# A change to a kernel

A Trainium2 kernel in Tile. Each change is traced through the code before it is run; then its result is given, and at the end why.

## The inputs

From the reference program:

~~~python
D_MODEL = 1024
BATCH = 1
SEQ = 1024
DEPTH = 1
A_HEADS = D_MODEL // 128
A_HEAD_DIM = 64
A_WIDTH = A_HEADS * A_HEAD_DIM
A_PATTERNS = ((128, 1), (512, 4), (2048, 16))
BLK = 128
NEG = -1e30
B_HEADS = D_MODEL // 256
B_EXPAND = 128
B_HEAD_V = 128
B_WIDTH_K = B_HEADS * B_EXPAND
B_WIDTH = B_HEADS * B_HEAD_V
B_CHUNK = 64
FFN_HIDDEN = ((8 * D_MODEL // 3 + 255) // 256) * 256
PLE_DIM = 256
EPS = 1e-6
IN_SIZES = (A_WIDTH, A_WIDTH, A_WIDTH,
            B_WIDTH_K, B_WIDTH_K, B_WIDTH, B_WIDTH,
            D_MODEL, D_MODEL)
IN_TOTAL = sum(IN_SIZES)
IN_SPLITS = [int(s) for s in np.cumsum(IN_SIZES)[:-1]]
kernel_name = "hybrid_dilated_attn_hgrn2_gated_merge"
_first_inputs = setup_inputs
_narrow_inputs = setup_inputs
_drawn_inputs = setup_inputs
def setup_inputs(seed: int = 0) -> dict:
    key = jax.random.key(seed)
    ks = jax.random.split(key, 20)
    nrm = lambda k, shape, fan_in: jax.random.normal(k, shape, jnp.float32) * (fan_in ** -0.5)
    gain = lambda k, shape: 1.0 + 0.01 * jax.random.normal(k, shape, jnp.float32)
    return {
        "x": jax.random.normal(ks[0], (BATCH, SEQ, D_MODEL), jnp.float32),
        "p": jax.random.normal(ks[1], (DEPTH, BATCH, SEQ, PLE_DIM), jnp.float32),
        "norm_mix": gain(ks[2], (DEPTH, D_MODEL)),
        "w_in": nrm(ks[3], (DEPTH, D_MODEL, IN_TOTAL), D_MODEL),
        "hg_lb": 0.1 * jax.random.normal(ks[4], (DEPTH + 1, B_WIDTH_K), jnp.float32),
        "hg_norm": gain(ks[5], (DEPTH, B_HEAD_V)),
        "w_a_up": nrm(ks[6], (DEPTH, A_WIDTH, D_MODEL), A_WIDTH),
        "w_b_up": nrm(ks[7], (DEPTH, B_WIDTH, D_MODEL), B_WIDTH),
        "w_out": nrm(ks[8], (DEPTH, D_MODEL, D_MODEL), D_MODEL),
        "norm_ffn": gain(ks[9], (DEPTH, D_MODEL)),
        "w_gu": nrm(ks[10], (DEPTH, D_MODEL, 2 * FFN_HIDDEN), D_MODEL),
        "w_down": nrm(ks[11], (DEPTH, FFN_HIDDEN, D_MODEL), FFN_HIDDEN),
        "norm_ple": gain(ks[12], (DEPTH, D_MODEL)),
        "w_pe": nrm(ks[13], (DEPTH, PLE_DIM, D_MODEL), PLE_DIM),
        "w_pg": nrm(ks[14], (DEPTH, D_MODEL, D_MODEL), D_MODEL),
        "norm_final": gain(ks[15], (D_MODEL,)),
    }
def setup_inputs(seed=0):
    import zlib
    import numpy as np
    out = dict(_first_inputs(seed))
    spreads = {}
    factors = {}
    for name, (base, spread) in spreads.items():
        noise = np.random.default_rng([zlib.crc32(name.encode()), seed]).standard_normal(out[name].shape)
        drawn = base * np.exp(spread * noise) if base else spread * noise
        out[name] = __import__('jax').numpy.asarray(drawn.astype(out[name].dtype))
    for name, factor in factors.items():
        out[name] = (out[name] * factor).astype(out[name].dtype)
    return out
def setup_inputs(seed=0):
    out = dict(_narrow_inputs(seed))
    wider = {'norm_mix': 8.82, 'hg_norm': 12.0, 'norm_ffn': 9.75, 'norm_ple': 12.0, 'norm_final': 6.44}
    for name, times in wider.items():
        mean = out[name].mean()
        out[name] = (mean + times * (out[name] - mean)).astype(out[name].dtype)
    return out
def setup_inputs(seed=0):
    import zlib
    import numpy as np
    out = dict(_drawn_inputs(seed))
    spreads = {}
    factors = {'norm_ple': 3.035}
    for name, (base, spread) in spreads.items():
        noise = np.random.default_rng([zlib.crc32(name.encode()), seed]).standard_normal(out[name].shape)
        drawn = base * np.exp(spread * noise) if base else spread * noise
        out[name] = __import__('jax').numpy.asarray(drawn.astype(out[name].dtype))
    for name, factor in factors.items():
        out[name] = (out[name] * factor).astype(out[name].dtype)
    return out
~~~

## The kernel

This version passes the check below. Parts that the changes do not touch are left out, as marked.

~~~python
import math
from collections import deque
from contextlib import ExitStack
from itertools import chain, islice
import numpy as np
import concourse.bass as bass
import concourse.tile as tile
from concourse import mybir
from concourse._compat import with_exitstack
F32 = mybir.dt.float32
F32R = mybir.dt.float32r
U8 = mybir.dt.uint8
AF = mybir.ActivationFunctionType
ALU = mybir.AluOpType
PSUM = bass.MemoryType.PSUM
DRAM = bass.MemoryType.DRAM
P = 128
S = 1024
D = 1024
KD = D // P
NTOK = S // P
AW = 512
NPAIR = 4
HB = 4
FH = 2816
NF = FH // P
ORDER = (1, 5, 7, 2, 3, 4, 6)
DOWN_ORDER = (1, 5, 2, 6, 3, 7, 4)
NH = NF // 2
PARTS = ((0, 4), (4, 4), (8, 3))
WARM = 12
NSTART, NTOGETHER = 4, 3
LEAD, EVERY = (1, 1), (1, 2)
Y_ROW, Y_PV, Y_START = (0.4, 0.9), (0.6, 0.8), 0.5
SCALE_A, SCALE_B = 0.9, (1.6, 1.3, 1.3, 1.3, 1.0)
EPS = 1e-6
LEVELS = (1, 2, 4, 8, 16, 32, 64)
V_MIX, V_FFN, V_PLE, V_FIN, V_LB0, V_LB1, V_HGN = 0, 8, 16, 24, 32, 36, 40
NVEC = 41
class Ring:
    count = 0
    def __init__(self, pool, tags):
        self.pool, self.tags, self.n = pool, list(tags), 0
    def next(self, shape, dtype, name):
        tag = self.tags[self.n % len(self.tags)]
        self.n += 1
        Ring.count += 1
        return self.pool.tile(list(shape), dtype, tag=tag, name=f"{name}_{Ring.count}")
class Then:
    def __init__(self, first, n, rest):
        self.rings = [first] * n + [rest]
    def next(self, *args):
        return (self.rings.pop(0) if len(self.rings) > 1 else self.rings[0]).next(*args)
class Filler:
    def __init__(self):
        self.queue, self.credit = deque(), 0.0
    def add(self, gen):
        self.queue.append(gen)
        return gen
    def step(self):
        gen = self.queue[0]
        try:
            return next(gen)
        except StopIteration:
            self.queue.popleft()
            return 0.0
    def run(self, us):
        self.credit += us
        while self.queue and self.credit > 0:
            self.credit -= self.step()
        if not self.queue:
            self.credit = 0.0
    def finish(self, gen=None):
        while self.queue if gen is None else gen in self.queue:
            self.step()
    def along(self, steps, scale):
        for us in steps:
            self.run(us * scale)
def drain(gen):
    for _ in gen:
        pass
def beside(steps, prep):
    for us in steps:
        next(prep, None)
        yield us
    drain(prep)
@with_exitstack
def block_kernel(ctx: ExitStack, tc: tile.TileContext, a: dict, out: bass.AP):
    nc = tc.nc
    pe, dve, act, pool = nc.tensor, nc.vector, nc.scalar, nc.gpsimd
    cp = ctx.enter_context(tc.tile_pool(name="cp", bufs=1))
    sm = ctx.enter_context(tc.tile_pool(name="sm", bufs=8))
    sb = ctx.enter_context(tc.tile_pool(name="sb", bufs=1))
    ps = ctx.enter_context(tc.tile_pool(name="ps", bufs=1, space=PSUM))
    dr = ctx.enter_context(tc.tile_pool(name="dr", bufs=1, space=DRAM))
    def ring(ids):
        return Ring(sb, [f"s{i}" for i in ids])
    def half_ring(ids):
        return Ring(sb, [f"h{i}" for i in ids])
    def pring(*tags):
        return Ring(ps, tags)
    ident = cp.tile([P, P], F32, name="ident")
    ones = cp.tile([P, P], F32, name="ones")
    lmask = cp.tile([P, len(LEVELS), P // 2], U8, name="lmask")
    vec = cp.tile([P, NVEC], F32, name="vec")
    eps = cp.tile([P, 1], F32, name="eps")
    ones_r = cp.tile([P, P], F32R, name="ones_r")
    dve.memset(ones, 1.0)
    act.copy(ones_r, ones)
    dve.memset(eps, EPS)
    def f32(t):
        return t.bitcast(F32)
    RAW, HI, LO = ring(range(0, 3)), ring(range(3, 6)), ring([8, 6, 7])
    def weight(src, shape, hi_ring=None, lo_ring=None):
        raw = RAW.next(shape, F32, "wr")
        nc.sync.dma_start(raw, src)
        hi = (hi_ring or HI).next(shape, F32R, "wh")
        lo = (lo_ring or LO).next(shape, F32R, "wl")
        pool.tensor_scalar(hi, raw, 1.0, 0.0, ALU.mult, ALU.add)
        dve.tensor_sub(lo, raw, f32(hi))
        return hi, lo
    def weight_parts(src, shape):
        raw, hi, lo = RAW.next(shape, F32, "wr"), HI.next(shape, F32R, "wh"), LO.next(shape, F32R, "wl")
        def part(j):
            ks = slice(4 * j, 4 * j + 4)
            nc.sync.dma_start(raw[:, ks], src[:, ks])
            pool.tensor_scalar(hi[:, ks], raw[:, ks], 1.0, 0.0, ALU.mult, ALU.add)
            dve.tensor_sub(lo[:, ks], raw[:, ks], f32(hi)[:, ks])
        return (hi, lo), part
    def gemm_steps(dst, w, x, c0, n, ks, first=True, last=True):
        hi, lo = w
        for k in ks:
            xh, xl = x[k]
            pe.matmul(dst, hi[:, k, :], xh[:, c0 : c0 + n], start=first and k == ks[0], stop=False)
            pe.matmul(dst, hi[:, k, :], xl[:, c0 : c0 + n], start=False, stop=False)
            pe.matmul(dst, lo[:, k, :], xh[:, c0 : c0 + n], start=False, stop=last and k == ks[-1])
            yield 3 * 0.214 * n / 512
    def gemm(*args, **kw):
        drain(gemm_steps(*args, **kw))
    def newton(y, acc, tmp):
        dve.tensor_mul(tmp, y, y)
        dve.scalar_tensor_tensor(tmp, tmp, -0.5, acc, op0=ALU.mult, op1=ALU.mult)
        return dve.scalar_tensor_tensor(y, tmp, 1.5, y, op0=ALU.add, op1=ALU.mult)
    def rstd_rep(dst, sq, bank, inv, t1, t2, first=True):
        pe.matmul(bank, ones, sq, start=first, stop=True)
        act.activation(dst, bank, AF.Abs_reciprocal_sqrt, bias=eps, scale=inv)
        read = act.activation(t1, bank, AF.Identity, bias=eps, scale=inv)
        return read, newton(dst, t1, t2)
    def split(src, hr, lr):
        h, l = hr.next([P, S], F32R, "h"), lr.next([P, S], F32R, "l")
        act.copy(h, src)
        dve.tensor_sub(l, src, f32(h))
        return h, l
    def split_gain(src, gcol, hi, lo):
        act.activation(hi, src, AF.Identity, scale=vec[:, gcol : gcol + 1])
        dve.scalar_tensor_tensor(lo, src, vec[:, gcol : gcol + 1], f32(hi), op0=ALU.mult, op1=ALU.subtract)
    halves = c0, c1 = slice(0, 512), slice(512, 1024)
    def block(slots, src, eng=dve):
        t = slots.next([P, 2, 512], F32R, "B")
        act.copy(t[:, 0], src)
        eng.tensor_sub(t[:, 1], src, f32(t)[:, 0])
        return t[:, 0], t[:, 1]
    def right_b11(f, i, n, slots):
        return block(slots, f[i][:, c0])
    def right_t1(f, i, n, slots, eng=dve):
        dve.tensor_sub(f[i][:, c0], f[i][:, c1], f[i][:, c0])
        return block(slots, f[i][:, c0], eng)
    def right_t3(f, i, n, slots, eng=dve):
        pool.tensor_sub(f[i][:, c1], f[i + n][:, c1], f[i][:, c1])
        return block(slots, f[i][:, c1], eng)
    def right_b21(f, i, n, slots):
        return block(slots, f[i + n][:, c0])
    def right_b22(f, i, n, slots):
        return block(slots, f[i + n][:, c1])
    def right_t4(f, i, n, slots, t2=None, eng=dve):
        if t2 is None:
            t2 = f[i + n][:, c1]
            pool.tensor_sub(t2, t2, f[i][:, c0])
        dve.tensor_sub(f[i + n][:, c0], f[i + n][:, c0], t2)
        return block(slots, f[i + n][:, c0], eng)
    def right_t2(f, i, n, slots, t2=None, eng=dve):
        return block(slots, f[i + n][:, c1] if t2 is None else t2, eng)
    RIGHT = {1: right_b11, 5: right_t1, 7: right_t3, 2: right_b21, 3: right_b22, 4: right_t4, 6: right_t2}
    def product_part(dst, q, right, more, first, last):
        for k, (bh, bl) in enumerate(right):
            end = last and k == len(right) - 1
            pe.matmul(dst, q[:, 0, k], bh, start=first and not more and k == 0, stop=False, skip_group_check=more)
            pe.matmul(dst, q[:, 0, k], bl, start=False, stop=False, skip_group_check=more)
            pe.matmul(dst, q[:, 1, k], bh, start=False, stop=end, skip_group_check=more)
    def winograd(units, qr, sr, after=()):
        def lefts():
            for src0, src1, n in units:
                w0, w1 = RAW.next([P, 2 * n, P], F32, "w0"), RAW.next([P, 2 * n, P], F32, "w1")
                nc.sync.dma_start(w0, src0)
                nc.sync.dma_start(w1, src1)
                a11, a12, a21, a22 = w0[:, :n], w0[:, n:], w1[:, :n], w1[:, n:]
                s12, s34 = sr.next([P, 2, n, P], F32, "s12"), sr.next([P, 2, n, P], F32, "s34")
                s1, s2, s3, s4 = s12[:, 0], s12[:, 1], s34[:, 0], s34[:, 1]
                pool.tensor_add(s1, a21, a22)
                pool.tensor_sub(s3, a11, a21)
                pool.tensor_sub(s2, s1, a11)
                pool.tensor_sub(s4, a12, s2)
                left = {1: a11, 2: a12, 3: s4, 4: a22, 5: s1, 6: s2, 7: s3}
                for m in ORDER:
                    q = qr.next([P, 2, n, P], F32R, "q")
                    act.copy(q[:, 0], left[m])
                    dve.tensor_sub(q[:, 1], left[m], f32(q)[:, 0])
                    yield q
        left_gen, ahead, unit_gen = chain(lefts(), after), [], iter(enumerate(units))
        banks = (pring("b0", "b1", "b2", "ov"), pring("pt0", "pt1", "sp"))
        def lead():
            ahead.extend(islice(left_gen, len(qr.tags) - len(ahead)))
        def next_left():
            lead()
            return ahead.pop(0)
        def product(dst, n, right, more):
            product_part(dst, next_left(), right[:n], more, True, True)
        def unit(right, tr):
            i, (_, _, n) = next(unit_gen)
            if i % 2 == 0:
                b1, b2, b3, b4 = (banks[0].next([P, 512], F32, "u") for _ in range(4))
            else:
                b1, b2 = (banks[1].next([P, 512], F32, "u") for _ in range(2))
                b34 = banks[1].next([P, 2, 512], F32, "u")
                b3, b4 = b34[:, 0], b34[:, 1]
            m, v = tr.next([P, 2, 512], F32, "m"), tr.next([P, 2, 512], F32, "v")
            bank = {1: b1, 2: b1, 3: b4, 4: b3, 5: b4, 6: b2, 7: b3}
            kept = {1: m[:, 0], 5: m[:, 1]}
            m57, u = v[:, 0], v[:, 1]
            for j in ORDER:
                product(bank[j], n, right[j], j in (2, 3, 4))
                if j in kept:
                    act.copy(kept[j], bank[j])
                if j == 7:
                    dve.tensor_add(m57, b3, kept[5])
                if j == 6:
                    dve.tensor_add(u, b2, kept[1])
                yield j, {2: b1, 3: b4, 4: b3, 7: m57, 6: u}.get(j)
        return unit, next_left, lead
    H = ring(range(9, 25))
    SQ = ring([47])
    MS = pring("pt0")
    TMP = ring([37, 38])
    EV = half_ring([0, 1, 2])
    sg_dram = dr.tile([16, P, S], F32, name="sg_dram")
    def gate_row(j):
        return (j % 2) * 8 + j // 2
    XR, SQT = ring(range(25, 33)), ring([39, 40])
# ... lines 249 to 251 left out
    scratch = cp.tile([P, 1], F32, name="scratch")
    act.activation(scratch, eps, AF.Square)
    warm = MS.next([P, 512], F32, "warm")
    for _ in range(WARM):
        pe.matmul(warm[:, :P], ones, ones, start=True, stop=True)
    w_start = [weight_parts(a["w_in"][20 + t], [P, KD, P]) for t in range(NTOGETHER)]
    both = ps.tile([P, 2, 512], F32, tag="sp", name="start")
    banks = [ps.tile([P, 512], F32, tag=t, name=f"start_{t}") for t in ("b0", "b1", "b2", "ov")]
    banks = [banks[:2], banks[2:], [both[:, 0], both[:, 1]]]
    TB = {5: (33, 34, 35, 36), 7: (41, 42, 43, 44), 4: (25, 26, 27, 45), 6: (32, 29, 30, 48)}
    right = {j: [None] * 4 for j in TB}
    def start_rights(j, i):
        for k in {5: (i,), 7: (i + 4,)}.get(j, ()):
            act.activation(xr8[k], xr8[k], AF.Identity, scale=vec[:, V_MIX + k : V_MIX + k + 1])
        right[j][i] = RIGHT[j](xr8, i, 4, ring([TB[j][i]]))
    def latest(engine):
        return next(i for i in reversed(nc.cur_bb.bb.instructions) if i.engine == engine)
    for k in range(KD):
        xr = XR.next([P, S], F32, "xr")
        h, l = H.next([P, S], F32R, "xh"), H.next([P, S], F32R, "xl")
        for c, cs in enumerate(halves if k == 0 else [slice(0, S)]):
            nc.sync.dma_start(xr[:, cs], a["xT"][k][:, cs])
            if k == 0:
# ... lines 275 to 279 left out
            split_gain(xr[:, cs], V_MIX + k, h[:, cs], l[:, cs])
        xg.append((h, l))
        xr8.append(xr)
        if k == 0:
            w_start[2][1](0)
# ... lines 285 to 292 left out
        for ((hi, lo), _), bs in zip(w_start, banks):
            for b, cs in zip(bs, halves):
                pe.matmul(b, hi[:, k, :], h[:, cs], start=k == 0, stop=False)
                pe.matmul(b, hi[:, k, :], l[:, cs], start=False, stop=False)
                pe.matmul(b, lo[:, k, :], h[:, cs], start=False, stop=k == KD - 1)
        if k == 6:
            nc.sync.dma_start(ident, a["ident"])
# ... lines 300 to 302 left out
    rs = ring([46]).next([P, S], F32, "rs")
    t1, t2 = TMP.next([P, S], F32, "t"), TMP.next([P, S], F32, "t")
    for c in range(2):
        cs = slice(c * 512, c * 512 + 512)
        scale_read, _ = rstd_rep(rs[:, cs], sqs[:, cs], MS.next([P, 512], F32, "ms"), 1.0 / D, t1[:, cs], t2[:, cs])
    with tc.issue_after(last_sum.ins):
        w_next = weight(a["w_in"][20 + NTOGETHER], [P, KD, P], ring([45]), ring([48]))
# ... lines 310 to 313 left out
    banks.append([ps.tile([P, 512], F32, tag=t, name=f"start_{t}") for t in ("pt1", "pt0")])
    for b, cs in zip(banks[-1], halves):
        gemm(b, w_next, xg, cs.start, 512, range(KD))
    GT = ring([37, 38, 39])
    for t, bs in enumerate(banks):
        ev = GT.next([P, S], F32, "gt")
        for c, cs in enumerate(halves):
            emptied = dve.tensor_mul(ev[:, cs], bs[c], rs[:, cs])
            first_emptied = emptied if t < 2 else first_emptied
        nc.sync.dma_start(sg_dram[gate_row(t)], ev)
    MM = pring("b0", "b1", "b2", "sp", "ov")
    QK, VR, PT = ring(range(25, 34)), ring([39, 37, 38, 40, 36, 2, 5, 7]), ring([45, 48])
    PR = (ring([34, 35]), ring(range(41, 45)))
    OT = half_ring([3])
    ya_dram = dr.tile([NPAIR, P, S], F32, name="ya_dram")
    yb_dram = dr.tile([HB, P, S], F32, name="yb_dram")
    qk_dram = dr.tile([2 * NPAIR, P, S], F32, name="qk_dram")
    hg_dram = {n: dr.tile([HB, P, S], F32, name=f"hg{n}_dram") for n in "fkqg"}
    def proj_chunk(dst, w, c):
        cs = slice(c * 512, c * 512 + 512)
        b = MM.next([P, 512], F32, "mm")
        yield from gemm_steps(b, w, xg, c * 512, 512, range(KD))
        dve.tensor_mul(dst, b, rs[:, cs])
    def qk_parts(p, h, res):
# ... lines 338 to 341 left out
        for cs in halves:
            raw = EV.next([P, 512], F32, "qr")
            for o in both:
                nc.sync.dma_start(raw[o], qk_dram[2 * p][rows, cs])
            yield
            act.copy(q[:, cs], raw)
            act.copy(kh[:, cs], f32(kl)[:, cs])
            yield
            dve.tensor_sub(q[64:, cs], raw[64:], f32(q)[64:, cs])
            dve.tensor_sub(kl[:, cs], f32(kl)[:, cs], f32(kh)[:, cs])
            yield
    def nat_gemm(b, wts, t):
        ts_ = slice(t * P, (t + 1) * P)
        for k in range(KD):
            hi, lo = wts[k // 4]
            xh, xl = xg[k]
            pe.matmul(b, xh[:, ts_], hi[:, k % 4, :], start=(k == 0), stop=False)
            pe.matmul(b, xh[:, ts_], lo[:, k % 4, :], start=False, stop=False)
            pe.matmul(b, xl[:, ts_], hi[:, k % 4, :], start=False, stop=(k == KD - 1))
            yield 3 * 0.107
    def v_gemm(half, vs):
        wts = [weight(a["w_v"][half, j], [P, 4, 256]) for j in range(2)]
        for t in range(NTOK):
            if t % 2 == 0:
                vs.append(VR.next([P, 2, 4, 2, 64], F32R, "v"))
            v = vs[-1]
            b = MM.next([P, 512], F32, "mm")[:, :256]
# ... lines 369 to 374 left out
            )
    def gate_gemm(j, w=None):
        w = w or weight(a["w_in"][20 + j], [P, KD, P])
        for c in range(2):
            ev = EV.next([P, 512], F32, "gt")
            yield from proj_chunk(ev, w, c)
            nc.sync.dma_start(sg_dram[gate_row(j)][:, c * 512 : c * 512 + 512], ev)
    SEG = {1: (256,), 2: (256,), 3: (384,), 4: (512,), 5: (512, 256), 6: (512, 256), 7: (512, 384), 8: (512, 512)}
    def attend_rows(g, qkh, rows):
        q, kh, kl = qkh
        pr2 = None
        for i in range(4 * g, 4 * g + 4):
            n = (i + 1) * P
            sp = ps.tile([P, S], F32, tag="sp", name=f"sp{Ring.count}")
# ... lines 389 to 401 left out
            m = sm.tile([P, 1], F32, tag="m", name="m")
            den = sm.tile([P, 1], F32, tag="den", name="den")
            rd = sm.tile([P, 1], F32, tag="rd", name="rd")
# ... lines 405 to 413 left out
    def attend_values(p, h, g, rows, vs):
        hh = (2 * p + h) % 4
        s_, o_ = slice(64 * h, 64 * h + 64), slice(64 - 64 * h, 128 - 64 * h)
        ov = ps.tile([P, 512], F32, tag="ov", name=f"ov{p}{h}{g}")
        nj = 4 * g + 4
        def pv(j, c0, pth):
            lv = vs[j // 2][:, j % 2, hh].rearrange("p a d -> p (a d)")
            pe.matmul(ov[:, c0:], lv, pth[:, 0, c0:], start=(j == 0), stop=False)
            pe.matmul(ov[:, c0:], lv, pth[:, 1, c0:], start=False, stop=(j == nj - 1))
        behind = None
        for j in range(nj):
            i0 = max(0, j - 4 * g)
            pt = ps.tile([P, 512], F32, tag=f"pt{j % 2}", name=f"pt{p}{h}{g}{j}")
# ... lines 427 to 442 left out
    def together(values, rows, lead, every):
        yield from islice(rows, lead)
        for n, us in enumerate(values):
            yield us
            if n % every == every - 1:
                yield from islice(rows, 1)
        yield from rows
    HP = pring("sp", "pt0", "pt1", "ov")
    VN = ring([39, 37, 38, 40])
    FR, QR, GR, KR = ring([25, 29]), ring([26, 30]), ring([27, 28]), ring([33, 34])
    GS, AR = ring([31, 32]), ring([41, 7])
    QD, KN, ST = ring([42, 43]), ring([44]), ring([45])
    N1, N2, N3 = ring([48]), ring([47]), ring([36])
    def ib_gemm(half, vn):
        wts = [weight(a["w_ib"][half, j], [P, 4, 256]) for j in range(2)]
        vn += [VN.next([P, 4, 256], F32, "vn") for _ in range(2)]
        for t in range(NTOK):
            b = MM.next([P, 512], F32, "mm")[:, :256]
            yield from nat_gemm(b, wts, t)
            act.activation(vn[t // 4][:, t % 4, :], b, AF.Identity, scale=rn[:, t : t + 1])
    def hg_parts(hd):
        res = {n: r.next([P, S], F32, n) for n, r in (("f", FR), ("k", KR), ("q", QR), ("g", GR))}
        for n, t in res.items():
            nc.sync.dma_start(t, hg_dram[n][hd])
        return res
# ... lines 468 to 482 left out
    def double(hl, res):
        view = lambda t: t.rearrange("p (n two h) -> p n two h", two=2, h=hl)
        whole = res["whole"][hl].rearrange("p (n two) -> p n two", two=2)
        kv, qv = view(res["k"]), view(res["qd"])
        eng = pool if hl == LEVELS[-1] else dve
        for t, half in ((kv, 0), (qv, 1)):
            by = whole[:, :, 1 - half : 2 - half]
            eng.tensor_mul(t[:, :, half, :], t[:, :, half, :], by if hl == 1 else by.to_broadcast([P, S // (2 * hl), hl]))
# ... lines 491 to 549 left out
        t1, t2 = N1.next([P, S], F32, "t1"), N2.next([P, S], F32, "t2")
# ... lines 551 to 568 left out
    lb, oml = cp.tile([P, HB], F32, name="lb"), cp.tile([P, HB], F32, name="oml")
    e0, e1 = cp.tile([P, HB], F32, name="e0"), cp.tile([P, HB], F32, name="e1")
# ... lines 571 to 580 left out
    right[1], right[2], right[3] = (
        [(h[:, cs], l[:, cs]) for h, l in xg[k0 : k0 + 4]] for k0, cs in ((0, c0), (4, c0), (4, c1))
    )
    for j in range(NTOGETHER + 1, NSTART):
        drain(gate_gemm(j))
    units = [(j, j + 1) for j in range(0, 20, 2)]
    proj_unit, _, proj_lead = winograd([(a["w_in"][i], a["w_in"][j], 4) for i, j in units], ring(range(3, 8)), Then(ring([40, 47]), 2, ring([28, 31])))
    with tc.issue_after(first_emptied.ins), tc.issue_after(scale_read.ins):
        proj_lead()
# ... lines 590 to 595 left out
    TG, EO = ring([37, 38, 39]), ring([40, 47, 8])
    def proj_dst(j):
        if j < 8:
            return qk_dram[j]
        return hg_dram["fg"[j % 2]][j // 2 - 4] if j < 16 else hg_dram["q"][j - 16]
    rn = cp.tile([P, NTOK], F32, name="rn")
    for tiles in units:
        done = dict(proj_unit(right, TG))
        e0, e1 = (EO.next([P, S], F32, "pj") for _ in range(2))
        dve.tensor_add(e0[:, c1], done[3], done[6])
        dve.tensor_add(e1[:, c0], done[4], done[6])
        pool.tensor_add(e1[:, c1], done[7], done[6])
        if tiles[0] < 8:
            dve.scalar_tensor_tensor(e0[:, c0], done[2], -0.125, rs[:, c0], op0=ALU.mult, op1=ALU.mult)
            dve.scalar_tensor_tensor(e0[:, c1], e0[:, c1], -0.125, rs[:, c1], op0=ALU.mult, op1=ALU.mult)
        else:
            dve.tensor_mul(e0[:, c0], done[2], rs[:, c0])
            dve.tensor_mul(e0[:, c1], e0[:, c1], rs[:, c1])
        pool.tensor_mul(e1, e1, rs)
        if 8 <= tiles[0] < 16:
            hd = tiles[0] // 2 - 4
            k = EO.next([P, S], F32, "k")
            act.activation(e0, e0, AF.Sigmoid)
            pool.tensor_scalar(e0, e0, oml[:, hd : hd + 1], lb[:, hd : hd + 1], ALU.mult, ALU.add)
            pool.tensor_scalar(k, e0, -1.0, 1.0, ALU.mult, ALU.add)
            nc.sync.dma_start(hg_dram["k"][hd], k)
            for cs in halves:
# ... lines 623 to 632 left out
    MA, YA = ring(range(17, 25)), ring(range(9, 17))
    ya, ma = [], []
    def gates_a(d0):
        for d in range(d0, d0 + 4):
            ma.append(MA.next([P, S], F32, "ma"))
            nc.sync.dma_start(ma[d], sg_dram[d])
        for m in ma[d0:]:
            act.activation(m, m, AF.Sigmoid)
    def ya_parts():
        for j in range(NPAIR):
            yr = RAW.next([P, S], F32, "yr")
            nc.sync.dma_start(yr, ya_dram[j])
            ya.append(split(yr, YA, YA))
        yield 0.0
    def merge_a(d):
        w = weight(a["w_up"][d][:, :4], [P, 4, P])
        if d % 4 == 0:
            gates_a(d)
        m = ma[d]
        for c, cs in enumerate(halves):
            b = MM.next([P, 512], F32, "mm")
            yield from gemm_steps(b, w, ya, c * 512, 512, range(4))
            dve.tensor_mul(m[:, cs], b, m[:, cs])
    fill = Filler()
    gates = iter(range(NSTART, 16))
    def add_gates(n=None):
        for j in islice(gates, n):
            fill.add(gate_gemm(j))
# ... lines 661 to 663 left out
    MM = pring("b0", "b1", "b2")
    NB = ring([47]).next([P, S], F32, "nb")
    nc.sync.dma_start(NB, a["nb"])
    drain(v_gemm(0, vs[0]))
    RAW, HI, LO = ring([0, 1]), ring([3, 4]), ring([8, 6])
# ... lines 669 to 672 left out
    groups = [(p, h, g) for p in range(NPAIR) for h in range(2) for g in range(2)]
    for (p, h, g), after in zip(groups, groups[1:] + [None]):
        if (p, h, g) == (2, 0, 0):
            fill.finish(v_last)
# ... lines 677 to 679 left out
        prep = iter(())
        if p + 1 < NPAIR and g == 1:
            prep = qk_parts(p + 1, h, qk)
        if p == 3 and (h, g) == (1, 0):
            hg = [hg_parts(0)]
        if p == 3 and (h, g) == (1, 1):
            prep = hg_start(hg[0])
        next_rows, ahead = [], iter(())
        if after:
            p1, h1, g1 = after
            ahead = attend_rows(g1, qk[p1, h1], next_rows)
        values = attend_values(p, h, g, rows, vs[p // 2])
        fill.along(beside(together(values, ahead, LEAD[g], EVERY[g]), prep), SCALE_A)
        rows = next_rows
    fill.finish(ib_last)
    RAW, HI, LO = ring([0, 1, 2]), ring([3, 4, 5]), ring([8, 6])
    def overlapped(hd):
        front = chain(hg_start(hg[hd]) if hd else (), hg_scores(hg[hd])) if hd < HB else iter(())
        if hd:
            for us in hg_output(hd - 1, vn[(hd - 1) // 2], **hg[hd - 1]):
                yield us
                yield from islice(front, 1)
        if hd + 1 < HB:
            hg.append(hg_parts(hd + 1))
        yield from front
    add_gates()
# ... lines 706 to 713 left out
    MM = pring("b0", "b1", "b2", "sp", "pt0", "pt1", "ov")
    def mm():
        return MM.next([P, 512], F32, "mm")
    LO = ring([8, 6, 7])
    YB, SG, MH = ring([27, 33, 37, 39, 31, 32, 43, 44]), ring([35, 36, 34, 40]), ring(range(9, 25))
    yb, mx, later = [], [], []
    def split_half(src, hl, cs):
        act.copy(hl[0][:, cs], src[:, cs])
        dve.tensor_sub(hl[1][:, cs], src[:, cs], f32(hl[0])[:, cs])
    for j in range(HB):
        yr = RAW.next([P, S], F32, "yr")
        nc.sync.dma_start(yr, yb_dram[j])
        yb.append(split(yr, YB, YB))
    for d in range(KD):
        w = weight(a["w_up"][d][:, 4:], [P, 4, P])
# ... lines 729 to 732 left out
        for cs in halves:
            b = mm()
            gemm(b, w, yb, cs.start, 512, range(4))
            dve.tensor_mul(sb_[:, cs], b, sb_[:, cs])
            (dve if d > 4 else pool).tensor_add(sb_[:, cs], sb_[:, cs], ma[d][:, cs])
            later.append((sb_, hl, cs))
            if len(later) > 1:
                split_half(*later.pop(0))
        mx.append(hl)
    split_half(*later.pop())
    x1_dram = dr.tile([KD, P, S], F32, name="x1_dram")
    act_dram = dr.tile([NF, P, S], F32, name="act_dram")
    def pair(r, name):
        return [r.next([P, 512], F32, name) for _ in range(2)]
    def square(d, c, x, sums, sq_ring, eng):
        if d == 0:
            act.activation(sums[c], x, AF.Square)
        else:
            sq = sq_ring.next([P, 512], F32, "sq")
            act.activation(sq, x, AF.Square)
            eng.tensor_add(sums[c], sums[c], sq)
    def token_scale(rs, sums, tmps):
        for c in range(2):
            rstd_rep(rs[c], sums[c], mm(), 1.0 / D, tmps[0], tmps[1])
    RS = dict(zip(ORDER, [list(range(j, j + 4)) for j in (35, 39, 43, 9, 13, 17, 21)]))
    SUMS, RS2 = half_ring([0, 1]), half_ring([2, 3])
    XS, XG = ring([25, 26]), ring(range(27, 35))
    SLOTS = {j: ring(r) for j, r in RS.items()}
    sums = pair(SUMS, "sums")
    xs, right = [None] * KD, {j: [] for j in ORDER}
    for d in (0, 4, 1, 5, 2, 6, 3, 7):
        x = XS.next([P, S], F32, "x1")
        nc.sync.dma_start(x, a["xT"][d])
        w = weight(a["w_out"][d], [P, KD, P])
        bs = [mm(), mm()]
        if d == 0:
            for b, cs in zip(bs, halves):
                gemm(b, w, mx, cs.start, 512, range(KD - 1), last=False)
        for b, cs in zip(bs, halves):
            gemm(b, w, mx, cs.start, 512, range(KD - 1 if d == 0 else 0, KD), first=d > 0)
            dve.tensor_add(x[:, cs], b, x[:, cs])
        nc.sync.dma_start(x1_dram[d], x)
        g = XG.next([P, S], F32, "xg")
        xs[d] = g
        for c, cs in enumerate(halves):
            act.activation(g[:, cs], x[:, cs], AF.Identity, scale=vec[:, V_FFN + d : V_FFN + d + 1])
        for j in ORDER[:2] if d < 4 else ORDER[2:3]:
            right[j].append(RIGHT[j](xs, d % 4, 4, SLOTS[j]))
        if d >= 4:
            f = xs[d - 4]
            pool.tensor_sub(f[:, c0], g[:, c1], f[:, c0])
        for c, cs in enumerate(halves):
            square(d, c, x[:, cs], sums, RS2, pool)
    for j in ORDER[3:]:
        t2 = [(xs[i][:, c0],) if j in (4, 6) else () for i in range(4)]
        right[j] = [RIGHT[j](xs, i, 4, SLOTS[j], *t2[i]) for i in range(4)]
    first_dram = dr.tile([NH, P, 2, 512], F32, name="first_dram")
    second_dram = dr.tile([NH, P, 2, 512], F32, name="second_dram")
    t_dram = {j: dr.tile([NH, P, 512], F32, name=f"t{j}_dram") for j in (5, 7, 4, 6)}
    down_src = {1: first_dram[:, :, 0], 2: second_dram[:, :, 0], 3: second_dram[:, :, 1]}
    down_src.update({j: t for j, t in t_dram.items()})
    S_SLOTS = [ring([i]) for i in range(16, 22)]
    def down_lefts():
        need = {1: ((0, 0),), 5: ((1, 0), (1, 1)), 2: ((0, 1),), 6: ((0, 0),), 3: ((0, 1),), 7: ((0, 0), (1, 0)), 4: ((1, 1),)}
        sums = {}
        for j in DOWN_ORDER:
            for d in range(4):
                for p, (k0, n) in enumerate(PARTS):
                    raw = RAW.next([P, 2, n, P], F32, "w")
                    for i, (row, half) in enumerate(need[j]):
                        nc.sync.dma_start(raw[:, i], a[f"w_dn{p}"][d + 4 * row, half])
                    x, src = raw[:, 0], raw[:, 0]
                    if j == 5:
                        if p == 0:
                            sums[d, 0] = S_SLOTS[d].next([P, 2, n, P], F32, "s")
                        if p == 2 and d % 2 == 0:
                            sums[d, 2] = S_SLOTS[4 + d // 2].next([P, 2, n, P], F32, "s")
                    if j in (5, 6, 3):
                        src = sums[d - d % 2, 2][:, d % 2] if p == 2 else sums[d, 0][:, p]
                        if j == 5:
                            dve.tensor_add(src, x, raw[:, 1])
                        elif j == 6:
                            dve.tensor_sub(src, src, x)
                        else:
                            dve.tensor_sub(src, x, src)
                    if j == 7:
                        dve.tensor_sub(src, x, raw[:, 1])
                    q = QR.next([P, 2, n, P], F32R, "q")
                    act.copy(q[:, 0], src)
                    dve.tensor_sub(q[:, 1], src, f32(q)[:, 0])
                    yield q
    T, QR = ring([29, 30, 31, 34, 8]), ring(range(3, 8))
    ffn_unit, next_left, _ = winograd(
        [(a["w_gu"][2 * ft], a["w_gu"][2 * ft + 1], 4) for ft in range(NF)], QR, ring([47, 48]), down_lefts()
    )
    BT, TT, TH = ring([25, 26]), ring([27]), half_ring([0, 1])
    DOWN_SLOTS = ring([28, 32, 33] + RS[1] + RS[5]), ring(RS[7] + RS[2] + RS[3][:3])
    STAGE = ring([26, 27])
    def down_rights(n, right):
        for i0 in range(0, NH, 2):
            m = min(2, NH - i0)
            t = STAGE.next([P, 2, 512], F32, "st")
            nc.sync.dma_start(t[:, :m], down_src[DOWN_ORDER[n]][i0 : i0 + m].rearrange("i p t -> p i t"))
            for i in range(m):
                right.append(block(DOWN_SLOTS[n % 2], t[:, i]))
                yield
    rs, down_right = None, {n: [] for n in range(len(DOWN_ORDER))}
    for ft in range(NF):
        done = {}
        if ft == NF - 1:
            ahead = down_rights(0, down_right[0])
        for j, r in ffn_unit(right, T):
            done[j] = r
            if ft == NF - 1:
                for _ in islice(ahead, {1: 6, 5: 5}.get(j, 0)):
                    pass
            if j == 2 and rs is not None:
                gs = T.next([P, S], F32, "gs")
                dve.tensor_mul(gs[:, c0], r, rs[0])
                act.activation(gs[:, c0], gs[:, c0], AF.Silu)
        if rs is None:
            rs = pair(RS2, "rs")
            t = ring([33]).next([P, 2, 512], F32, "t")
            token_scale(rs, sums, [t[:, 0], t[:, 1]])
            gs = T.next([P, S], F32, "gs")
            dve.tensor_mul(gs[:, c0], done[2], rs[0])
            act.activation(gs[:, c0], gs[:, c0], AF.Silu)
        us = T.next([P, S], F32, "us")
        if ft >= NH:
            bt = BT.next([P, 2, 512], F32, "bt")
            nc.sync.dma_start(bt[:, 0], first_dram[ft - NH, :, 1])
            nc.sync.dma_start(bt[:, 1], t_dram[5][ft - NH])
        dve.tensor_add(gs[:, c1], done[3], done[6])
        dve.tensor_mul(gs[:, c1], gs[:, c1], rs[1])
        act.activation(gs[:, c1], gs[:, c1], AF.Silu)
        dve.tensor_add(us[:, c0], done[4], done[6])
        pool.tensor_add(us[:, c1], done[7], done[6])
        dve.tensor_mul(us[:, c0], us[:, c0], gs[:, c0])
        dve.tensor_mul(us[:, c1], us[:, c1], gs[:, c1])
        halves_of = us.rearrange("p (c t) -> p c t", c=2)
        if ft < NH:
            t1 = TH.next([P, 512], F32, "t1")
            nc.sync.dma_start(first_dram[ft], halves_of)
            dve.tensor_sub(t1, us[:, c1], us[:, c0])
            nc.sync.dma_start(t_dram[5][ft], t1)
        else:
            i = ft - NH
            nc.sync.dma_start(second_dram[i], halves_of)
            t23, t4 = TT.next([P, 2, 512], F32, "t23"), TH.next([P, 512], F32, "t4")
            dve.tensor_sub(t23[:, 0], us[:, c1], bt[:, 1])
            dve.tensor_sub(t4, us[:, c0], t23[:, 0])
            pool.tensor_sub(t23[:, 1], us[:, c1], bt[:, 0])
            nc.sync.dma_start(t_dram[6][i], t23[:, 0])
            nc.sync.dma_start(t_dram[4][i], t4)
            nc.sync.dma_start(t_dram[7][i], t23[:, 1])
    XA, KEEP, OUT = ring([29, 30, 31, 34, 16, 17, 18, 19]), [ring([22, 23]), ring([24, 25])], ring([8, 48])
    xa, sums, x3 = {}, pair(SUMS, "sums"), {}
    SQ2 = ring([47])
    X3 = ring(RS[7] + RS[2] + [13, 14, 15, 20, 21, 24, 25, 26])
    def bank_set(n):
        if n == 0:
            return [ps.tile([P, 512], F32, tag=t, name=f"dn{t}{Ring.count}") for t in ("b0", "b1", "b2", "ov")]
        two = ps.tile([P, 2, 512], F32, tag="sp", name=f"dnsp{Ring.count}")
        one = [ps.tile([P, 512], F32, tag=t, name=f"dn{t}{Ring.count}") for t in ("pt0", "pt1")]
        return [*one, two[:, 0], two[:, 1]]
    def kept_tiles(r, name):
        pairs = [r.next([P, 2, 512], F32, name) for _ in range(2)]
        return [pairs[d // 2][:, d % 2] for d in range(4)]
    def residual(i):
        xa[i] = XA.next([P, S], F32, "xa")
        nc.sync.dma_start(xa[i], x1_dram[i])
        return xa[i]
    def next_norm(i, c):
        if i not in x3:
            x3[i] = X3.next([P, S], F32R, "xh"), X3.next([P, S], F32R, "xl")
        x, cs = xa[i][:, halves[c]], halves[c]
        split_gain(x, V_PLE + i, x3[i][0][:, cs], x3[i][1][:, cs])
        square(i, c, x, sums, SQ2, pool)
    def down_result(j, d, b):
        if j == 1:
            act.copy(u[d], b)
        if j == 5:
            act.copy(m57[d], b)
        if j == 2:
            t = OUT.next([P, 512], F32, "t")
# ... lines 918 to 922 left out
        if j == 3:
            t = OUT.next([P, 512], F32, "t")
            dve.tensor_add(t, b, u[d])
            dve.tensor_mul(t, t, rs[1])
            dve.tensor_add(xa[d][:, c1], xa[d][:, c1], t)
        if j == 7:
            t, x = OUT.next([P, 512], F32, "t"), residual(d + 4)
            dve.tensor_add(m57[d], b, m57[d])
            dve.tensor_add(t, m57[d], u[d])
            dve.tensor_mul(t, t, rs[1])
            dve.tensor_add(x[:, c1], x[:, c1], t)
            dve.tensor_mul(u[d], u[d], rs[0])
            pool.tensor_add(x[:, c0], x[:, c0], u[d])
        if j == 4:
            t, x = OUT.next([P, 512], F32, "t"), xa[d + 4]
# ... lines 938 to 940 left out
    banks = {}
    for n, j in enumerate(DOWN_ORDER):
        if j in (1, 5, 6, 7):
            banks[j] = bank_set(1 if j == 5 else 0)
        b, more = banks[{2: 1, 3: 5, 4: 7}.get(j, j)], j in (2, 3, 4)
        ahead = down_rights(n + 1, down_right[n + 1]) if n + 1 < len(DOWN_ORDER) else iter(())
        for d in range(4):
            for p, (k0, m) in enumerate(PARTS):
                product_part(b[d], next_left(), down_right[n][k0 : k0 + m], more, p == 0, p == len(PARTS) - 1)
            down_result(j, d, b[d])
# ... lines 951 to 959 left out
    PX, PW = ring([41, 23, 47, 48]), ring([38, 42, 28, 7])
    WH, WL = ring([3, 4, 33, 35]), ring([5, 6, 36, 37])
    RF, T4 = ring([27, 22]), ring([8, 32, 39, 40])
    px = []
    for k in range(2):
        pr = RAW.next([P, S], F32, "pr")
        nc.sync.dma_start(pr, a["pT"][k])
        px.append(split(pr, PX, PX))
    wpe = [weight(a["w_pe"][j], [P, 2, 512], PW, PW) for j in range(2)]
    rs = None
    sumf, rf = RF.next([P, S], F32, "sumf"), RF.next([P, S], F32, "rf")
    def ple(d, w, c0, n):
        nonlocal rs
        cs = slice(c0, c0 + n)
        b = mm()[:, :n]
        gemm(b, w, x3, c0, n, range(KD))
        if rs is None:
            rs = pair(RS2, "rs3")
            token_scale(rs, sums, [T4.next([P, 512], F32, "t") for _ in range(2)])
        hi, lo = wpe[d // 4]
        o = (d % 4) * P
# ... lines 981 to 984 left out
        act.activation(t, t, AF.Sigmoid)
        if d == KD - 1 and c0 + n == S:
            act.activation(scratch, t[:, :1], AF.Abs_reciprocal_sqrt)
            g, t = t, T4.next([P, 512], F32, "t")[:, :n]
        else:
            g = t
        dve.tensor_mul(t, b2, g)
        x = xa[d][:, cs]
        dve.tensor_add(x, x, t)
        if d == 0:
            act.activation(sumf[:, cs], x, AF.Square)
        else:
            if d == KD - 1 and c0 + n == S:
                dve.tensor_mul(t, x, x)
            else:
                act.activation(t, x, AF.Square)
            if d < KD - 1:
                pool.tensor_add(sumf[:, cs], sumf[:, cs], t)
        act.activation(x, x, AF.Identity, scale=vec[:, V_FIN + d : V_FIN + d + 1])
        return t
    OS = ring([25, 26])
    later = []
    def finish(c0, n, t, last):
        cs = slice(c0, c0 + n)
        t1, t2 = (T4.next([P, 512], F32, "t")[:, :n] for _ in range(2))
        b = mm()[:, :n]
        pe.matmul(b, ones, sumf[:, cs], start=True, stop=False)
        rstd_rep(rf[:, cs], t, b, 1.0 / D, t1, t2, first=False)
        if last:
            for j in range(2):
                o = OS.next([P, 4, n], F32, "o")
                for d in range(4):
                    (pool if d == 3 else dve).tensor_mul(o[:, d, :], xa[4 * j + d][:, cs], rf[:, cs])
                nc.sync.dma_start(out[4 * j : 4 * j + 4, :, cs].rearrange("d p t -> p d t"), o)
            return
        def scaled(d):
            x = xa[d][:, cs]
            (pool if d % 2 else dve).tensor_mul(x, x, rf[:, cs])
            nc.sync.dma_start(out[d][:, cs], x)
        later.extend((scaled, d) for d in range(KD))
    for d in range(4):
        w = weight(a["w_pg"][d], [P, KD, P], WH, WL)
        for cs in halves:
# ... lines 1028 to 1030 left out
    for c0, n in ((0, 512), (512, 256), (768, 256)):
# ... lines 1032 to 1048 left out
        right = np.arange(P).reshape(-1, 2, h)[:, 1].reshape(1, -1)
        lm.append((s // (2 * h) == right // (2 * h)) & (s % (2 * h) < h))
    lm = np.stack(lm, 1)
    return nb, lm.astype(np.float32), np.eye(P, dtype=np.float32)
def _tiles(w):
    k, n = w.shape
    return np.ascontiguousarray(w.reshape(k // P, P, n // P, P).transpose(2, 1, 0, 3))
def _strips(w):
    return np.ascontiguousarray(w.reshape(2, 4, P, 2, 256).transpose(3, 0, 2, 1, 4))
# ... lines 1058 to 1064 left out
    gu = _tiles(i["w_gu"][0]).reshape(2, NF, P, KD, P).transpose(1, 0, 2, 3, 4).reshape(2 * NF, P, KD, P)
# ... lines 1066 to 1087 left out
def kernel(**inputs):
# ... lines 1089 to 1092 left out
    args = {
        k: nc.dram_tensor(k, v.shape, mybir.dt.from_np(v.dtype), kind="ExternalInput").ap() for k, v in arrays.items()
    }
    o = nc.dram_tensor("outT", (KD, P, S), F32, kind="ExternalOutput").ap()
# ... lines 1097 to 1102 left out
~~~

## The check

Each version is built for the chip and then run in the instruction-level simulator with its race detector on. The run must end, and the outputs must be finite and agree with the reference within bounds. A version can fail by a data race, a semaphore race, a deadlock, NaN or inf, wrong values, a read of memory that it has not written, or a refusal by the build. The simulator fills memory that was never written with NaN and refuses most reads of bytes that still belong to an earlier tile. Tile gives a tile its slot at its first write; tiles of one tag take their slots in the order in which the code first writes them, while other ready work may be reordered; a deadlock over slots is found when the kernel is built.

## Change 1, to the kernel above

~~~diff
--- before.py
+++ after.py
@@ -187,12 +187,21 @@
             pe.matmul(dst, q[:, 0, k], bh, start=first and not more and k == 0, stop=False, skip_group_check=more)
             pe.matmul(dst, q[:, 0, k], bl, start=False, stop=False, skip_group_check=more)
             pe.matmul(dst, q[:, 1, k], bh, start=False, stop=end, skip_group_check=more)
-    def winograd(units, qr, sr, after=()):
+    def winograd(units, qr, sr, after=(), early=False):
         def lefts():
-            for src0, src1, n in units:
-                w0, w1 = RAW.next([P, 2 * n, P], F32, "w0"), RAW.next([P, 2 * n, P], F32, "w1")
-                nc.sync.dma_start(w0, src0)
-                nc.sync.dma_start(w1, src1)
+            def load(src, n, name):
+                w = RAW.next([P, 2 * n, P], F32, name)
+                nc.sync.dma_start(w, src)
+                return w
+            def split_left(x, n):
+                q = qr.next([P, 2, n, P], F32R, "q")
+                act.copy(q[:, 0], x)
+                dve.tensor_sub(q[:, 1], x, f32(q)[:, 0])
+                return q
+            second = None
+            for i, (src0, src1, n) in enumerate(units):
+                w0 = second if early and i == 1 else load(src0, n, "w0")
+                w1 = load(src1, n, "w1")
                 a11, a12, a21, a22 = w0[:, :n], w0[:, n:], w1[:, :n], w1[:, n:]
                 s12, s34 = sr.next([P, 2, n, P], F32, "s12"), sr.next([P, 2, n, P], F32, "s34")
                 s1, s2, s3, s4 = s12[:, 0], s12[:, 1], s34[:, 0], s34[:, 1]
@@ -201,11 +210,11 @@
                 pool.tensor_sub(s2, s1, a11)
                 pool.tensor_sub(s4, a12, s2)
                 left = {1: a11, 2: a12, 3: s4, 4: a22, 5: s1, 6: s2, 7: s3}
-                for m in ORDER:
-                    q = qr.next([P, 2, n, P], F32R, "q")
-                    act.copy(q[:, 0], left[m])
-                    dve.tensor_sub(q[:, 1], left[m], f32(q)[:, 0])
-                    yield q
+                for m in ORDER[1:] if early and i == 1 else ORDER:
+                    yield split_left(left[m], n)
+                    if early and i == 0 and m == ORDER[1]:
+                        second = load(units[1][0], n, "w0")
+                        yield split_left(second[:, :n], n)
         left_gen, ahead, unit_gen = chain(lefts(), after), [], iter(enumerate(units))
         banks = (pring("b0", "b1", "b2", "ov"), pring("pt0", "pt1", "sp"))
         def lead():
@@ -760,7 +769,7 @@
     SLOTS = {j: ring(r) for j, r in RS.items()}
     sums = pair(SUMS, "sums")
     xs, right = [None] * KD, {j: [] for j in ORDER}
-    for d in (0, 4, 1, 5, 2, 6, 3, 7):
+    for d in range(KD):
         x = XS.next([P, S], F32, "x1")
         nc.sync.dma_start(x, a["xT"][d])
         w = weight(a["w_out"][d], [P, KD, P])
@@ -776,14 +785,14 @@
         xs[d] = g
         for c, cs in enumerate(halves):
             act.activation(g[:, cs], x[:, cs], AF.Identity, scale=vec[:, V_FFN + d : V_FFN + d + 1])
-        for j in ORDER[:2] if d < 4 else ORDER[2:3]:
+        if d >= 4:
+            t2 = xs[d - 4][:, c0]
+            pool.tensor_sub(t2, g[:, c1], t2)
+        for j in (1, 5) if d < 4 else (7,):
             right[j].append(RIGHT[j](xs, d % 4, 4, SLOTS[j]))
-        if d >= 4:
-            f = xs[d - 4]
-            pool.tensor_sub(f[:, c0], g[:, c1], f[:, c0])
         for c, cs in enumerate(halves):
             square(d, c, x[:, cs], sums, RS2, pool)
-    for j in ORDER[3:]:
+    for j in (2, 3, 4, 6):
         t2 = [(xs[i][:, c0],) if j in (4, 6) else () for i in range(4)]
         right[j] = [RIGHT[j](xs, i, 4, SLOTS[j], *t2[i]) for i in range(4)]
     first_dram = dr.tile([NH, P, 2, 512], F32, name="first_dram")
@@ -823,7 +832,7 @@
                     yield q
     T, QR = ring([29, 30, 31, 34, 8]), ring(range(3, 8))
     ffn_unit, next_left, _ = winograd(
-        [(a["w_gu"][2 * ft], a["w_gu"][2 * ft + 1], 4) for ft in range(NF)], QR, ring([47, 48]), down_lefts()
+        [(a["w_gu"][2 * ft], a["w_gu"][2 * ft + 1], 4) for ft in range(NF)], QR, ring([47, 48]), down_lefts(), early=True
     )
     BT, TT, TH = ring([25, 26]), ring([27]), half_ring([0, 1])
     DOWN_SLOTS = ring([28, 32, 33] + RS[1] + RS[5]), ring(RS[7] + RS[2] + RS[3][:3])
@@ -836,12 +845,15 @@
             for i in range(m):
                 right.append(block(DOWN_SLOTS[n % 2], t[:, i]))
                 yield
+    g0, g1 = ffn_unit(right, T), ffn_unit(right, T)
+    begun = [next(g0), next(g0)], [next(g1)]
+    first_units = [chain(begun[0], g0), chain(begun[1], g1)]
     rs, down_right = None, {n: [] for n in range(len(DOWN_ORDER))}
     for ft in range(NF):
         done = {}
         if ft == NF - 1:
             ahead = down_rights(0, down_right[0])
-        for j, r in ffn_unit(right, T):
+        for j, r in first_units.pop(0) if first_units else ffn_unit(right, T):
             done[j] = r
             if ft == NF - 1:
                 for _ in islice(ahead, {1: 6, 5: 5}.get(j, 0)):
@@ -853,7 +865,9 @@
         if rs is None:
             rs = pair(RS2, "rs")
             t = ring([33]).next([P, 2, 512], F32, "t")
-            token_scale(rs, sums, [t[:, 0], t[:, 1]])
+            for c in range(2):
+                bank = ps.tile([P, 512], F32, tag="b1", name=f"ms{c}")
+                rstd_rep(rs[c], sums[c], bank, 1.0 / D, t[:, 0], t[:, 1])
             gs = T.next([P, S], F32, "gs")
             dve.tensor_mul(gs[:, c0], done[2], rs[0])
             act.activation(gs[:, c0], gs[:, c0], AF.Silu)
~~~

### Trace

1. Hunks in order.
- `winograd` gains `early`. `lefts()` gets the helpers `load` and `split_left`. With `early`, unit 1's `w0` is loaded and its left 1 yielded after unit 0's left 5. Touches `RAW` s0..s2, `qr` s3..s7, `sr` s47/s48.
- The `w_out` loop runs d in natural order, which touches the `XG` slots s27..s34 and `sums`.
- The in-place T2 subtraction moves before the right-7 block. The tuples `(1, 5)`, `(7,)`, `(2, 3, 4, 6)` replace slices of `ORDER`.
- The FFN `winograd` call passes `early=True`.
- Two unit generators start before the ft loop: two products of unit 0, one of unit 1. This touches `T` s29,30,31,34,8 and all eight PSUM banks.
- The first two ft trips use `first_units`.
- The token scale uses PSUM tag b1 twice instead of `mm()`.

2. Does the producer order of lefts match the consumer order? `ORDER` is (1,5,7,2,3,4,6). Producer: u0.1, u0.5, then on resume `second = load(units[1][0], n, "w0")` and u1.1, then u0.7, 2, 3, 4, 6; unit 1 then runs `ORDER[1:]` = 5,7,2,3,4,6. Consumer: `next(g0), next(g0)` takes u0.1 and u0.5, `next(g1)` takes u1.1. Trip ft=0 resumes g0 at 7,2,3,4,6; ft=1 resumes g1 at 5 and on. They match one for one. Units 2..21 are plain, and `down_lefts()` follows after left 154 as before. The projection call keeps `early=False`, so `w0` and `w1` are both loaded and all of `ORDER` is yielded.

3. Can a RAW slot be retaken too soon? With three slots in rotation, write r for the first: u0.w0=r, u0.w1=r+1, second=r+2, u1.w1=r again. That fourth load is emitted at unit 1's loop head, after unit 0's left 6. Readers of u0.w0 are lefts 1 and 2 and the pool subtractions for s2, s3 and s4, all emitted by then. u2.w0 takes r+1 and u2.w1 takes r+2, after unit 1's lefts are all emitted. `second` lives through unit 1 as `w0`, and a11, a12 come from it. Similarly `s12`, `s34` of unit 1 take s47, s48 only after unit 0's lefts 6 and 3. No earlier tile has a use emitted after its successor.

4. The `q` ring: `lead()` fills `ahead` to 5, then one is popped. The sixth q is produced in the second `next_left`, after product 1 of unit 0 was emitted on q0's slot. The distance stays five, whatever unit the left belongs to. Slots s3..s7 last held `w_out` weights whose matmuls precede. Closed.

5. Does moving the T2 subtraction alter a value? For d=4: xs[0][:,c0] already holds T1 = c1 − c0 from `right_t1`, and its block was emitted at d=0. `pool.tensor_sub(t2, g[:, c1], t2)` gives B22 − T1 in c0. Then `right_t3` writes xs[0][:,c1] = xs[4][:,c1] − xs[0][:,c1]. The first touches c0 of f and only reads g's c1; the second touches c1 of f. They commute. d=7 does the same on xs[3] and xs[7].

6. Are `xs[d - 4]` and `f[i + n]` defined? In natural order xs[0..3] exist before d=4, and `xs[d] = g` precedes both uses. `right[1]`, `right[5]` grow for d=0..3 and `right[7]` for d=4..7, so list index equals k. The later loop `(2, 3, 4, 6)` equals `ORDER[3:]`; block 2 reads f[i+4][:,c0] for every i before `right_t4` overwrites it. `square` initialises `sums` at d==0, which is still first; only the rounding order of the sum changes.

7. T slots. Sequence: m0=29, v0=30, m1=31, v1=34, gs0=8, us0=29, gs1=30, us1=31, m2=34, v2=8, gs2=29, us2=30.
- us0 on 29: m0's last readers are the j==7 and j==6 adds of unit 0, emitted before ft 0's epilogue.
- gs1 on 30: v0 holds `done[7]` and `done[6]`, last read by `pool.tensor_add(us[:, c1], done[7], done[6])` in ft 0, before ft 1 reaches j==2.
- us1 on 31: m1's last read is unit 1's j==6 add. v1 on 34 stays whole until ft 1's epilogue ends, then m2 takes it.
- v2 on 8 follows gs0, last used in ft 0. From there four tiles per unit over five slots.
Each successor is first written after its predecessor's last emitted reader.

8. What did those slots hold before the early start? XG now gives xs[d] = s(27+d): 29 = xs[2], 30 = xs[3], 31 = xs[4], 34 = xs[7]. Their last readers are the right blocks of the `(2, 3, 4, 6)` loop, placed before `g0, g1`. Those blocks wait on `mx` slots s9..s24, which `w_out` matmuls release; nothing there waits on the FFN. `act.copy(kept[j], bank[j])` into m0 can wait for xs[2] without a cycle. Slot 33 for `t` was xs[6], also finished.

9. PSUM. Unit 0 takes tags b0,b1,b2,ov; unit 1 takes pt0,pt1 and two-bank sp: eight banks. Unit 1's left-1 product opens pt0 with start; its j==2 product adds there later with `more`. By the Trainium skill's PSUM page, a starting matmul clears only its own bank's written bits on its quadrants, so unit 0's work between leaves pt0 intact. Does anything else write pt0 in between? The token scale would have through `mm()`; now it names tag b1.

10. Is tag b1 free when the scale runs? In unit 0, Python `b2` is tag b1, used by j==6 only and read by `dve.tensor_add(u, b2, kept[1])` before that yield. `done[2]`, `done[3]`, `done[4]` are tags b0, ov, b2, still live and untouched. The c=1 tile reuses b1 after both activations of c=0, emitted inside `rstd_rep`. Unit 2 takes b1 later. The names `ms0`, `ms1` are made once, since `rs` is then set.

11. Skipping two `mm()` calls shifts the seven-tag rotation for later `ple` work. Reuse distance is unchanged in the printed uses, and `bank_set` names its own tags; parts of `ple` and the lines after the down loop are left out, so those are not judged.

12. Python flow: `begun` is a tuple of two lists; `chain(begun[0], g0)` gives j=1,5 then the rest. At ft=0, `rs` is None through j==2, so gs0 is made after the loop; at ft=1, j==2 comes from the live generator with `rs` set. Unit indices 0,1 go to g0,g1 in first-`next` order, and ft=2 gets i=2 on the b0 set. ft=21 gets i=21, the last.

13. `SUMS` h0/h1 are reused by `TH` first at ft 0's `t1`, after the token scale reads `sums`. `rs` takes h2/h3 after the last square tiles. All new operands on pool are SBUF. Closed.

14. Weighing: left order, RAW, T and PSUM lifetimes all close. The riskiest access is the token scale's matmul into tag b1 while both units are open; the j==6 read of `b2` closes it. The forecast is a pass, with residual doubt for the left-out lines and the shifted bank rotation.

Verdict before the run: it passes the check (chance of passing: 90 in 100).

### Result

The version passed the check. It also gave the right result on a Trainium2 chip.

## Why change 1 passed

A near version deadlocked:

~~~text
DeadlockException: Deadlock detected!
Tile w0_1055_8046 (needed by I-8047, InstDMACopy from kernel.py::194) is waiting for a slot of tag 's0' of pool 'sb' (bufs=1); all of that tag's slots are held by w1_1017_7769.
Tile mm_1009_7706 (needed by I-7707, InstMatmult from kernel.py::145) is waiting for a slot of tag 'pt0' of pool 'ps' (bufs=1); all of that tag's slots are held by u_992_7597.
Tile w1_1056_8048 (needed by I-8049, InstDMACopy from kernel.py::194) is waiting for a slot of tag 's1' of pool 'sb' (bufs=1); all of that tag's slots are held by w0_1036_7907.
[cut]
~~~

From that version to this one:

~~~diff
--- before.py
+++ after.py
@@ -789,9 +789,11 @@
             t2 = xs[d - 4][:, c0]
             pool.tensor_sub(t2, g[:, c1], t2)
-        for j in (1, 5) if d < 4 else (7, 2, 3, 6, 4):
-            sums_there = (t2,) if j in (4, 6) else ()
-            right[j].append(RIGHT[j](xs, d % 4, 4, SLOTS[j], *sums_there))
+        for j in (1, 5) if d < 4 else (7,):
+            right[j].append(RIGHT[j](xs, d % 4, 4, SLOTS[j]))
         for c, cs in enumerate(halves):
-            square(d, c, x[:, cs], sums, RS2, dve)
+            square(d, c, x[:, cs], sums, RS2, pool)
+    for j in (2, 3, 4, 6):
+        t2 = [(xs[i][:, c0],) if j in (4, 6) else () for i in range(4)]
+        right[j] = [RIGHT[j](xs, i, 4, SLOTS[j], *t2[i]) for i in range(4)]
     first_dram = dr.tile([NH, P, 2, 512], F32, name="first_dram")
     second_dram = dr.tile([NH, P, 2, 512], F32, name="second_dram")
@@ -864,5 +866,7 @@
             rs = pair(RS2, "rs")
             t = ring([33]).next([P, 2, 512], F32, "t")
-            token_scale(rs, sums, [t[:, 0], t[:, 1]])
+            for c in range(2):
+                bank = ps.tile([P, 512], F32, tag="b1", name=f"ms{c}")
+                rstd_rep(rs[c], sums[c], bank, 1.0 / D, t[:, 0], t[:, 1])
             gs = T.next([P, S], F32, "gs")
             dve.tensor_mul(gs[:, c0], done[2], rs[0])
~~~

The place most easily broken is the token scale. It is emitted in ft 0, when unit 1's left-1 product has already written `pt0`; its tiles on `pt1` and `sp` are named but not yet written, so they hold no slot. The line that keeps it right is `bank = ps.tile([P, 512], F32, tag="b1", name=f"ms{c}")`. In unit 0, tag `b1` is the Python `b2`, used by j==6 alone and read by `dve.tensor_add(u, b2, kept[1])`, which is emitted before the scale.

The near version called `token_scale`, hence `mm()`. The printed calls before it number 16 for `yb` and 16 for `w_out`, and 32 mod 7 is 4, so the next tag is `pt0`. The message names `mm_1009_7706` waiting for `pt0`, held by `u_992_7597`. That is unit 1's `b1`: counting on from it, the printed `next` calls up to the token scale take 993 to 1008, so the scale's first bank is 1009. That bank is freed after `dve.tensor_mul(gs[:, c0], r, rs[0])` in ft 1, which needs `rs`, which needs that very matmul: a cycle. The `w0_1055` and `w1_1056` waits on `s0` and `s1` are likely downstream.

The deciding rule, that a tile waits for its tag's slot until the holder is released, is in the message; the cycle through `rs` is in the code. The other edits, right order and `pool` for squares, are not named by the message, and no run separates them. The passing version was also right on a chip.

The trace in hindsight. Steps 9 and 10 decided it: step 9 saw that `mm()` would have put the token scale on `pt0`, and step 10 showed `b1` free with `done[2]`, `done[3]` and `done[4]` on other tags. Step 9 asked only whether `pt0` would be written; it did not follow the wait through `rs` back to unit 1, which is how the near version stopped. The counts of 154 lefts, five `q` slots and eight banks recount correctly.

Step 11 rested on left-out lines; the pass settles its doubt about the shifted rotation for this build and run.

To carry over. When a unit's products are started before code that makes a scale the unit's own readers need, work out the PSUM tag each rotating ring hands that code, and check that the tag's holder can be released without the scale.
